# A change to a kernel

A Trainium2 kernel in Tile for eight cores. Each change is traced through the code before it is run; then its result is given, and at the end why.

## The inputs

From the reference program:

~~~python
D_MODEL = 1024
BATCH = 1
SEQ = 512
DEPTH = 2
N_EVEN = (DEPTH + 1) // 2
N_ODD = DEPTH // 2
GDN_HEAD_DIM = 128
GDN_WIDTH = D_MODEL // 2
GDN_HEADS = GDN_WIDTH // GDN_HEAD_DIM
CONV_K = 4
CHUNK = 64
S5_WIDTH = D_MODEL - GDN_WIDTH
S5_GROUP = 16
S5_GROUPS = S5_WIDTH // S5_GROUP
S5_STATE = 64
SB_HEAD_DIM = 128
SB_HEADS = D_MODEL // SB_HEAD_DIM
QBLOCK = 128
FFN_HIDDEN = -(-8 * D_MODEL // (3 * 256)) * 256
EVEN_IN = 4 * GDN_WIDTH + 2 * GDN_HEADS + S5_WIDTH
NORM_EPS = 1e-6
kernel_name = "hybrid_gdn_s5_stickbreak_adaln"
~~~

## The kernel

This version passes the check below. Parts that the changes do not touch are left out, as marked.

~~~python
import math
import numpy as np
import ml_dtypes
import concourse.bass as bass
import concourse.tile as tile
from concourse import mybir
BF = mybir.dt.bfloat16
F32 = mybir.dt.float32
I32 = mybir.dt.int32
AF = mybir.ActivationFunctionType
ALU = mybir.AluOpType
GROUPS = [list(range(8))]
EPS = 1e-6
NEG = -30000.0
MAGIC = 12582912.0
TWO_PI = 6.2831845
ALL = ("core_a", "core_b", "hbm")
def input_shard_spec():
    return {
        "s5_lam_re": (None, ALL, None),
        "s5_lam_im": (None, ALL, None),
        "s5_log_dt": (None, ALL),
# ... lines 23 to 32 left out
def _constants():
# ... lines 34 to 63 left out
    sgn = np.where(i < 64, 1.0, -1.0)
    cols = [
        ("jth", np.tile(jth, (128, 1))),
        ("jma", np.tile(jma, (128, 1))),
# ... lines 68 to 74 left out
        ("cidx", np.tile(np.arange(128.0), (128, 1))),
# ... lines 76 to 83 left out
def kernel(tc, ins, outs, dbg=None):
    nc = tc.nc
    out = outs[0]
    V, S, G, T, D = nc.vector, nc.scalar, nc.gpsimd, nc.tensor, nc.sync
    pid = nc.sync.partition_id()
    def bc(ap, axis, n):
        a = ap.unsqueeze(axis)
        shape = list(a.shape)
        shape[axis] = n
        return a.broadcast_to(shape)
# ... lines 94 to 97 left out
    with ExitStack() as st:
        ET = mybir.EngineType
        stM = ExitStack()
        st.enter_context(stM)
        stM.enter_context(tc.manual_schedule(engines={ET.PE, ET.Activation, ET.DVE, ET.Pool, ET.SP}))
        wp = st.enter_context(tc.sbuf_pool(name="wp", bufs=1))
        per = st.enter_context(tc.sbuf_pool(name="per", bufs=1))
# ... lines 105 to 114 left out
        def ps(dt=F32, shape=None):
            cnt[0] += 1
            return pp.tile(shape or [128, 512 if dt == F32 else 1024], dt, tag="ps", name=f"ps{cnt[0]}")
        def psb(dt=F32, shape=None):
            cnt[0] += 1
            return pb.tile(shape or [128, 512 if dt == F32 else 1024], dt, tag="pb", name=f"pb{cnt[0]}")
        def sb(shape, dt, name, pool=None, tag=None):
            return (pool or cur[0]).tile(shape, dt, name=name, **({"tag": tag} if tag else {}))
        def tap(name, a):
            if dbg is not None and name in dbg:
                D.dma_start(out=dbg[name], in_=a)
        pidg = nc.gpsimd.partition_id()
        tiny = wp.tile([1, 2], F32, name="tiny")
        V.memset(tiny[:], 1.0)
        def preload(fn):
            S.activation(tiny[:, 1:2], tiny[:, 0:1], fn)
        cvec = pA.tile([128, 8], BF, name="cvec")
        cb = wp.tile(list(cb_np.shape), BF, name="cb")
        xall = pA0.tile([128, 4, 1024], BF, name="xall")
        cf = wp.tile(list(cf_np.shape), F32, name="cf")
        adab = pA.tile([1, 1536], BF, name="adab")
        vst = pA.tile([42, 128], BF, name="vst")
        vlam = pA.tile([8, 128], BF, name="vlam")
        lrow = pA.tile([1, 6], BF, name="lrow")
        cvt = pA.tile([4, 384], BF, name="cvt")
        adas = ins["ada_w"].rearrange("l (p k) n -> l p k n", p=128)
        ada0 = pA0.tile([128, 8, 256], BF, name="ada0")
        W = pA0.tile([128, 8, 130], BF, name="W")
        hw = ins["hy_w_in"][0].rearrange("(k p) n -> p k n", p=128)
        cw = ins["hy_conv_w"][0]
        D.dma_start(out=cvec[:], in_=ins["c"][0].rearrange("(p k) -> p k", p=128))
        D.dma_start(out=lrow[:, 0:4], in_=ins["s5_log_dt"][0:1, :])
        D.dma_start(out=lrow[:, 4:5], in_=ins["hy_a_log"][0:1, :])
        D.dma_start(out=lrow[:, 5:6], in_=ins["hy_dt_bias"][0:1, :])
        S.dma_start(out=cb[:, 0:640], in_=cb_d[:, 0:640])
        S.dma_start(out=cf[:], in_=cf_d[:])
        D.dma_start(out=xall[:, 0:2, :], in_=ins["x"][0, 0:256, :].rearrange("(t p) d -> p t d", p=128))
        S.dma_start(out=xall[:, 2:4, :], in_=ins["x"][0, 256:512, :].rearrange("(t p) d -> p t d", p=128))
        D.dma_start(out=ada0[:], in_=adas[0][:, :, bass.ds(pid * 256, 256)])
        D.dma_start(out=adab[:, 0:256], in_=ins["ada_b"][0:1, bass.ds(pid * 256, 256)])
        D.dma_start(out=W[:, :, 128:129], in_=hw[:, :, bass.ds(pid // 2 + 2048, 1)])
        D.dma_start(out=W[:, :, 129:130], in_=hw[:, :, bass.ds(pid // 2 + 2052, 1)])
        D.dma_start(out=W[:, :, 0:128], in_=hw[:, :, bass.ds((pid // 2) * 128 + 512, 128)])
        V.memset(vst[:], 0.0)
        V.memset(cvt[:, 320:384], 0.0)
        G.dma_start(out=vst[0:16, :], in_=ins["norm_mix_w"].rearrange("l (k p) -> (l k) p", p=128))
        G.dma_start(out=cvt[:, 0:256].rearrange("j (s c) -> j s c", s=2), in_=cw[:, 0:1024].rearrange("j (s c) -> j s c", s=2)[:, :, bass.ds((pidg // 2) * 128, 128)])
        G.dma_start(out=cvt[:, 256:320], in_=cw[:, bass.ds(pidg * 64 + 1024, 64)])
        G.dma_start(out=vlam[0:4, :].rearrange("p (s c) -> p s c", s=2), in_=bc(ins["s5_lam_re"][0], 1, 2))
        G.dma_start(out=vlam[4:8, :].rearrange("p (s c) -> p s c", s=2), in_=bc(ins["s5_lam_im"][0], 1, 2))
        def cB(n):
            o, w = offb[n]
            return cb[:, o:o + w]
        def cF(n):
            o, w = offf[n]
            return cf[:, o:o + w]
        qd = sb([128, 2, 4, 640], BF, "qd")
        pj = sb([128, 2, 4, 128], BF, "pj")
        p0d = sb([128, 640], BF, "p0d")
        wd = sb([128, 4, 128], BF, "wd")
        a0 = sb([128, 8, 128], BF, "a0", per)
        us = sb([128, 4, 128], BF, "us")
        usm = sb([128, 4, 512], BF, "usm")
# ... lines 178 to 181 left out
        glu = wp.tile([128, 8, 576], BF, name="glu")
        glub = wp.tile([1, 576], BF, name="glub")
# ... lines 184 to 186 left out
        def zero(a):
            G.memset(a.bitcast(F32), 0.0)
        ident = cB("ident")
        cm = wp.tile([128, 512], F32, name="cm")
        MO = {"ones": 0, "incl": 128, "strict": 256, "halfsum": 384}
        def cM(n):
            return cm[:, MO[n]:MO[n] + 128]
        G.tensor_copy(out=cm[:], in_=cb[:, 128:640])
# ... lines 195 to 197 left out
        cact = pA.tile([128, 8], BF, name="cact")
        ctan = pA.tile([128, 8], F32, name="ctan")
        preload(AF.Tanh)
        S.activation(ctan[:], cvec[:], AF.Tanh, scale=0.5)
        V.tensor_scalar(out=ctan[:], in0=ctan[:], scalar1=0.5, scalar2=0.5, op0=ALU.mult, op1=ALU.add)
        V.tensor_tensor(out=cact[:], in0=ctan[:], in1=cvec[:], op=ALU.mult)
        def mvcol(p, j, wt, c0, boff):
            for k in range(8):
                T.matmul(p[:, j:j + 1], lhsT=wt[:, k, c0:c0 + 128], rhs=cact[:, k:k + 1], start=k == 0, stop=False)
            T.matmul(p[:, j:j + 1], lhsT=adab[:, boff:boff + 128], rhs=cB("ones")[0:1, 0:1], start=False, stop=True)
        def broadcast(dst, src, **kw):
            with tc.collective(replica_groups=GROUPS, shared_outs=[dst], sems=1) as cc:
                (r,) = cc.sems
                n = cc.remote_dma_broadcast_einops(dst, src, remote_sem=r, **kw)
                cc.wait_inc(r, n, acquire=[dst])
        ssx = sb([128, 4], F32, "ssx")
        rn = sb([128, 2, 512], F32, "rn", pA0)
# ... lines 215 to 217 left out
        pwarm = ps()
        T.matmul(pwarm[:, 0:6], lhsT=cB("ones")[0:1, :], rhs=lrow[:], start=True, stop=True)
        v5 = sb([128, 6], F32, "v5")
        V.tensor_copy(out=v5[:], in_=pwarm[:, 0:6])
        dtb = v5[:, 5:6]
        dt4 = sb([128, 5], F32, "dt4")
        S.activation(dt4[:], v5[:, 0:5], AF.Exp)
        def warm(n, w=512):
            for i in range(n):
                T.matmul(pwarm[:, 0:w], lhsT=ident, rhs=cb[:, 0:w], start=True, stop=True)
        def sqx(t):
            if t % 2 == 0:
                S.activation(junk, xall[:, t, :], AF.Square, accum_out=ssx[:, t:t + 1])
            else:
                V.scalar_tensor_tensor(out=junk2, in0=xall[:, t, :], scalar=1.0, in1=xall[:, t, :], op0=ALU.mult, op1=ALU.mult, accum_out=ssx[:, t:t + 1])
        warm(3)
        sqx(1)
        sqx(0)
        preload(AF.Abs_reciprocal_sqrt)
        sqx(3)
        sqx(2)
# ... lines 239 to 250 left out
        W2 = pA0.tile([128, 8, 320], BF, name="W2")
# ... lines 252 to 257 left out
        D.dma_start(out=W2[:, :, 0:128], in_=hw[:, :, bass.ds((pid // 2) * 128, 128)])
        D.dma_start(out=W2[:, :, 128:192], in_=hw[:, :, bass.ds(pid * 64 + 1024, 64)])
        D.dma_start(out=W2[:, :, 192:256], in_=hw[:, :, bass.ds(pid * 64 + 2056, 64)])
        D.dma_start(out=W2[:, :, 256:320], in_=hw[:, :, bass.ds(pid * 64 + 1536, 64)])
        D.dma_start(out=cb[:, 640:], in_=cb_d[:, 640:])
# ... lines 263 to 265 left out
        for s_ in range(3):
            T.matmul(pnm[:, 8 + s_ * 4:12 + s_ * 4], lhsT=cvt[:, s_ * 128:(s_ + 1) * 128], rhs=ident[0:4, 0:4], start=True, stop=True)
        vcv = sb([128, 28], F32, "vcv")
        V.tensor_copy(out=vcv[:], in_=pnm[:, 0:28])
        lre, lim = vcv[:, 20:24], vcv[:, 24:28]
# ... lines 271 to 275 left out
        V.scalar_tensor_tensor(out=sA[:], in0=mod0f[:, 8:16], scalar=1.0, in1=vcv[:, 0:8], op0=ALU.add, op1=ALU.mult)
# ... lines 277 to 287 left out
        ada1 = pA.tile([128, 8, 512], BF, name="ada1")
        ada2 = pA.tile([128, 8, 768], BF, name="ada2")
        cst = pA.tile([128, 128], BF, name="cst")
        b64 = pA.tile([64, 2, 4, 16], BF, name="b64")
        D.dma_start(out=cst[0:64, :].rearrange("p (s c) -> p s c", s=2), in_=bc(ins["s5_c_re"][0].rearrange("g h p -> (g h) p"), 1, 2))
        D.dma_start(out=cst[64:128, :].rearrange("p (s c) -> p s c", s=2), in_=bc(ins["s5_c_im"][0].rearrange("g h p -> (g h) p"), 1, 2))
        D.dma_start(out=b64[:, 0], in_=ins["s5_b_re"][0].rearrange("g p h -> p g h"))
        D.dma_start(out=b64[:, 1], in_=ins["s5_b_im"][0].rearrange("g p h -> p g h"))
        D.dma_start(out=vst[40:41, 0:64], in_=ins["hy_head_norm_w"][0:1, :])
        D.dma_start(out=vst[41:42, 64:128], in_=ins["s5_d"][0:1, :])
        D.dma_start(out=vst[16:32, :], in_=ins["norm_ffn_w"].rearrange("l (k p) -> (l k) p", p=128))
        D.dma_start(out=vst[32:40, :], in_=ins["final_norm_w"].rearrange("(k p) -> k p", p=128))
        D.dma_start(out=adab[:, 256:768], in_=ins["ada_b"][0:1, bass.ds(pid * 512 + 2048, 512)])
        D.dma_start(out=adab[:, 768:1536], in_=ins["ada_b"][1:2, bass.ds(pid * 768, 768)])
        D.dma_start(out=ada1[:], in_=adas[0][:, :, bass.ds(pid * 512 + 2048, 512)])
        D.dma_start(out=ada2[:], in_=adas[1][:, :, bass.ds(pid * 768, 768)])
        D.dma_start(out=glu[64:128, :, 64:576], in_=ins["s5_glu_w"][0].rearrange("(r p) n -> p r n", p=64))
        D.dma_start(out=glub[:, 64:576], in_=ins["s5_glu_b"][0:1, :])
        wo0 = wp.tile([128, 8, 1024], BF, name="wo0")
        D.dma_start(out=wo0[0:64], in_=ins["hy_w_out"][0, 0:512, :].rearrange("(r p) n -> p r n", p=64))
        D.dma_start(out=wo0[64:128], in_=ins["hy_w_out"][0, 512:1024, :].rearrange("(r p) n -> p r n", p=64))
        xo = wp.tile([128, 512], BF, name="xo")
# ... lines 310 to 314 left out
        def load_ffn(l, wp):
            wi = wp.tile([128, 8, 704], BF, name=f"fi{l}")
            src = ins["ffn_w_in"][l].rearrange("(k p) n -> p k n", p=128)
            D.dma_start(out=wi[:, :, 0:352], in_=src[:, :, bass.ds(pid * 352, 352)])
            D.dma_start(out=wi[:, :, 352:704], in_=src[:, :, bass.ds(pid * 352 + 2816, 352)])
            wo = wp.tile([128, 3, 1024], BF, name=f"fo{l}")
            for m, (a, n) in enumerate(((0, 128), (128, 128), (256, 96))):
                D.dma_start(out=wo[0:n, m, :], in_=ins["ffn_w_out"][l, a:a + n, :])
            return wi, wo
        fw0 = load_ffn(0, wp)
        sbw = wp.tile([128, 8, 384], BF, name="sbw")
# ... lines 326 to 328 left out
        def proj(w, c0, m=128):
            p = ps()
            for k in range(8):
                T.matmul(p[0:m, :], lhsT=w[:, k, c0:c0 + m], rhs=hn0[:, k, :], start=k == 0, stop=k == 7)
            return p
        def conv(pre, m, base):
            p = ps()
            for j in range(4):
                T.matmul(p[0:m, :], lhsT=dg[0:m, base + j, 0:m], rhs=pre[:, j:j + 512], start=j == 0, stop=j == 3)
            return p
# ... lines 339 to 345 left out
        V.tensor_copy(out=kpre[:, 3:515], in_=pk[:])
        gg = sb([128, 4], F32, "gg")
        S.activation(gg[:], pabv[:, 1, :], AF.Softplus, bias=dtb)
        def frac(dst, src, tmp, eng=V):
            eng.tensor_scalar(out=tmp, in0=src, scalar1=MAGIC, scalar2=None, op0=ALU.add)
            eng.scalar_tensor_tensor(out=dst, in0=tmp, scalar=-MAGIC, in1=src, op0=ALU.add, op1=ALU.subtract)
        V.tensor_scalar(out=gg[:], in0=gg[:], scalar1=dt4[:, 4:5], scalar2=-1.0, op0=ALU.mult, op1=ALU.mult)
        tap("gg", gg[:])
        sgg = sb([128, 4, 128], F32, "sgg")
        NS = 15
# ... lines 356 to 360 left out
        mag = sb([128, NS, 4], F32, "mag")
        angf, angtf = ang[:].rearrange("p a b -> p (a b)"), angt[:].rearrange("p a b -> p (a b)")
        V.tensor_tensor(out=aa[:], in0=lre, in1=dt4[:, 0:4], op=ALU.mult)
        V.tensor_tensor(out=mag[:], in0=bc(cF("jma"), 2, 4), in1=bc(aa[:], 1, NS), op=ALU.mult)
        thh = sb([128, 4], F32, "thh")
        V.scalar_tensor_tensor(out=th[:], in0=lim, scalar=-1.0 / (2 * math.pi), in1=dt4[:, 0:4], op0=ALU.mult, op1=ALU.mult)
        frac(th[:], th[:], tm4[:])
        V.tensor_tensor(out=ang[:], in0=bc(cF("jth"), 2, 4), in1=bc(th[:], 1, NS), op=ALU.mult)
        V.tensor_tensor(out=ang[:], in0=ang[:], in1=bc(cF("bias"), 2, 4), op=ALU.add)
# ... lines 370 to 373 left out
        tr = sb([128, NS, 4], F32, "tr")
# ... lines 375 to 378 left out
        rot = sb([128, 2, 4, 128], F32, "rot")
# ... lines 380 to 409 left out
        def l2n(i):
            S.activation(rn[:, i, :], pl2[i][:], AF.Abs_reciprocal_sqrt, scale=(1.0, 128.0)[i], bias=cF(("eps", "eps128")[i]))
            V.tensor_tensor(out=kqh[:, i, :], in0=kq[:, i, :], in1=rn[:, i, :], op=ALU.mult)
# ... lines 413 to 472 left out
        st.enter_context(stG)
        cur[0] = stG.enter_context(tc.sbuf_pool(name="pG", bufs=1, reuse_waits="tile"))
        def mm4(lhs, rhs, ident_rhs=None, w=128):
            p = ps()
            for t in range(4):
                sl = slice(t * w, (t + 1) * w)
                T.matmul(p[:, sl], lhsT=lhs[:, t, :], rhs=rhs[:, t, :], start=True, stop=ident_rhs is None)
                if ident_rhs is not None:
                    T.matmul(p[:, sl], lhsT=ident, rhs=ident_rhs[:, t, :], start=False, stop=True)
            return p[:].rearrange(f3, t=4)
        ntile = [0]
        def ev(eng, p):
            ntile[0] += 1
            o = cur[0].tile([128, 4, 128], BF, tag="nm", bufs=9, name=f"nm{ntile[0]}")
            if eng is S:
                S.copy(o[:], p)
            else:
                V.tensor_copy(out=o[:], in_=p)
            return o
# ... lines 492 to 495 left out
        x2 = ev(S, mm4(b2T, x1, x1))
        b4 = ev(V, mm4(b2T, b2))
        b4T = ev(S, mm4(b2, b2T))
        x4 = ev(V, mm4(b4T, x2, x2))
        b8T = ev(S, mm4(b4, b4T))
        x8 = ev(V, mm4(b8T, x4, x4))
        pkq = ps()
# ... lines 503 to 525 left out
        px = ps(BF)
# ... lines 527 to 531 left out
        def applyY(lhs, y, add, name):
            o = sb([128, 4, 192], BF, name)
            for hh in range(2):
                p = ps()
                for u in range(2):
                    t = hh * 2 + u
                    sl = slice(u * 192, (u + 1) * 192)
                    T.matmul(p[:, sl], lhsT=lhs[:, t, :], rhs=y[:, t, :], start=True, stop=not add)
                    if add:
                        T.matmul(p[:, sl], lhsT=ident, rhs=y[:, t, :], start=False, stop=True)
                src = p[:, 0:384].rearrange(f3, t=2)
                if hh == 0:
                    V.tensor_copy(out=o[:, 0:2, :], in_=src)
                else:
                    S.copy(o[:, 2:4, :], src)
            return o
        y1 = applyY(n1T, y0, True, "y1")
        n4T = ev(V, mm4(n2, n2T))
        y2 = applyY(n2T, y1, True, "y2")
        y3 = applyY(n4T, y2, True, "y3")
        y4 = applyY(x8T, y3, False, "y4")
        tap("y4", y4[:])
        vec = sb([128, 42], F32, "vec", per)
        p = psb()
        T.matmul(p[:, 0:42], lhsT=vst[:], rhs=ident[0:42, 0:42], start=True, stop=True)
        V.tensor_copy(out=vec[:], in_=p[:, 0:42])
        V.tensor_scalar(out=gz[:], in0=gz[:], scalar1=vec[0:64, 40:41], scalar2=None, op0=ALU.mult)
# ... lines 559 to 595 left out
        w1 = sb([128, 8, 4], F32, "w1")
        bst = sb([128, 2, 4, 16], F32, "bst")
        cc_ = sb([128, 2, 4, 16], F32, "cc_")
        bb = sb([128, 2, 4, 16], F32, "bb")
        bt = sb([128, 4, 16], F32, "bt")
        mg4 = sb([128, 4, 128], F32, "mg4")
        pt = sb([128, 2, 4, 4, 16], F32, "pt")
        vt = sb([128, 2, 4, 128], BF, "vt")
        rq = sb([128, 5, 4, 16], BF, "rq")
        qt = sb([128, 2, 5, 4, 16], F32, "qt")
        nm = {}
        def diag(v, t):
            return qd[:, v, t, 64:640].rearrange("p (g x) -> p g x", x=144)[:, :, 0:16]
        def outer(dst, a, b):
            n = a.shape[1]
            for j in range(n):
                G.tensor_tensor(out=dst[:, j], in0=bc(a[:, j], 2, 16), in1=b, op=ALU.mult)
        def s5stepsb():
            p = psb()
            T.matmul(p[:, 128:256], lhsT=cst[:], rhs=ident, start=True, stop=True)
            b64f = b64[:].rearrange("p a g h -> p (a g h)")
            T.matmul(p[0:64, 256:384], lhsT=ident[0:64, 0:64], rhs=b64f, start=True, stop=True)
            T.matmul(p[64:128, 256:384], lhsT=ident[0:64, 0:64], rhs=b64f, start=True, stop=True)
            V.tensor_scalar(out=cc_[:].rearrange("p a g h -> p (a g h)"), in0=p[:, 128:256], scalar1=cF("sgn"), scalar2=None, op0=ALU.mult)
            V.tensor_copy(out=bst[:].rearrange("p a g h -> p (a g h)"), in_=p[:, 256:384])
            G.tensor_tensor(out=tr[:], in0=tr[:], in1=mag[:], op=ALU.mult)
            nre, nim = w1[:, 0], tr[:, 11]
            G.tensor_scalar(out=w1[:, 0], in0=mag[:, 14], scalar1=1.0, scalar2=None, op0=ALU.add)
            G.tensor_tensor(out=w1[:, 0], in0=w1[:, 0], in1=thh[:], op=ALU.mult)
            G.tensor_tensor(out=w1[:, 0], in0=w1[:, 0], in1=tr[:, 10], op=ALU.mult)
            G.tensor_tensor(out=w1[:, 1], in0=tr[:, 12], in1=tr[:, 12], op=ALU.mult)
            G.tensor_scalar(out=w1[:, 1], in0=w1[:, 1], scalar1=-2.0, scalar2=None, op0=ALU.mult)
            G.tensor_tensor(out=w1[:, 0], in0=w1[:, 0], in1=w1[:, 1], op=ALU.add)
            G.tensor_tensor(out=w1[:, 2], in0=lre, in1=lre, op=ALU.mult)
            G.tensor_tensor(out=w1[:, 3], in0=lim, in1=lim, op=ALU.mult)
            G.tensor_tensor(out=w1[:, 2], in0=w1[:, 2], in1=w1[:, 3], op=ALU.add)
            V.reciprocal(w1[:, 2], w1[:, 2])
            G.tensor_tensor(out=w1[:, 4], in0=nre, in1=lre, op=ALU.mult)
            G.tensor_tensor(out=w1[:, 5], in0=nim, in1=lim, op=ALU.mult)
            G.tensor_tensor(out=w1[:, 4], in0=w1[:, 4], in1=w1[:, 5], op=ALU.add)
            G.tensor_tensor(out=w1[:, 4], in0=w1[:, 4], in1=w1[:, 2], op=ALU.mult)
            G.tensor_tensor(out=w1[:, 6], in0=nim, in1=lre, op=ALU.mult)
            G.tensor_tensor(out=w1[:, 7], in0=nre, in1=lim, op=ALU.mult)
            G.tensor_tensor(out=w1[:, 6], in0=w1[:, 6], in1=w1[:, 7], op=ALU.subtract)
            G.tensor_tensor(out=w1[:, 6], in0=w1[:, 6], in1=w1[:, 2], op=ALU.mult)
            fre, fim = bc(w1[:, 4], 2, 16), bc(w1[:, 6], 2, 16)
            G.tensor_tensor(out=bb[:, 0], in0=fre, in1=bst[:, 0], op=ALU.mult)
            G.tensor_tensor(out=bt[:], in0=fim, in1=bst[:, 1], op=ALU.mult)
            G.tensor_tensor(out=bb[:, 0], in0=bb[:, 0], in1=bt[:], op=ALU.subtract)
            G.tensor_tensor(out=bb[:, 1], in0=fre, in1=bst[:, 1], op=ALU.mult)
            G.tensor_tensor(out=bt[:], in0=fim, in1=bst[:, 0], op=ALU.mult)
            G.tensor_tensor(out=bb[:, 1], in0=bb[:, 1], in1=bt[:], op=ALU.add)
            for v in range(2):
                x1, x2 = (bb[:, 0], bb[:, 1]) if v == 0 else (bb[:, 1], bb[:, 0])
                outer(pt[:, 0], tr[:, 0:4], x1)
                outer(pt[:, 1], tr[:, 5:9], x2)
                G.tensor_tensor(out=pj[:, v, :, 64:128], in0=pt[:, 0].rearrange("p j g h -> p j (g h)"), in1=pt[:, 1].rearrange("p j g h -> p j (g h)"), op=ALU.subtract if v == 0 else ALU.add)
            G.tensor_copy(out=p0d[:, 64:640].rearrange("p (g x) -> p g x", x=144)[:, :, 0:16], in_=pj[:, 0, 0, 64:128].rearrange("p (g h) -> p g h", g=4))
            outer(qt[:, 0], tr[:, 0:5], cc_[:, 0])
            outer(qt[:, 1], tr[:, 5:10], cc_[:, 1])
            G.tensor_tensor(out=rq[:], in0=qt[:, 0], in1=qt[:, 1], op=ALU.subtract)
            outer(qt[:, 0, 0:4], tr[:, 1:5], cc_[:, 1])
            outer(qt[:, 1, 0:4], tr[:, 6:10], cc_[:, 0])
            for t in range(4):
                G.tensor_copy(out=diag(0, t), in_=rq[:, t + 1])
                V.scalar_tensor_tensor(out=diag(1, t), in0=qt[:, 0, t], scalar=-1.0, in1=qt[:, 1, t], op0=ALU.mult, op1=ALU.subtract)
            yield 0
            for g in range(4):
                V.tensor_scalar(out=usm[:, g, :], in0=us[:].rearrange("p s c -> p (s c)"), scalar1=cF("gm")[:, g:g + 1], scalar2=None, op0=ALU.mult)
            V.tensor_copy(out=mg4[:], in_=bc(mag[:, 13, :], 2, 128))
            V.memset(mg4[:, :, 0:1], 0.0)
            yield 1
            for v in range(2):
                p = psb(BF)
                for j in range(4):
                    T.transpose(p[:, j * 128:(j + 1) * 128], pj[:, v, j, :], ident)
                S.copy(vt[:, v].rearrange("p j s -> p (j s)"), p[:, 0:512])
                yield 1
            for v in range(2):
                nm["pv", v] = p = psb()
                for g in range(4):
                    for s_ in range(4):
                        T.matmul(p[:, g * 128:(g + 1) * 128], lhsT=vt[:, v, 3 - s_, :], rhs=usm[:, g, s_ * 128:(s_ + 1) * 128], start=s_ == 0, stop=s_ == 3)
                if v == 0:
                    yield 1
            r0, r1 = rot[:, 0].rearrange("p g c -> p (g c)"), rot[:, 1].rearrange("p g c -> p (g c)")
            sv = sb([128, 512], F32, "sv")
            sv2 = sb([128, 512], F32, "sv2")
            V.tensor_tensor(out=sv[:], in0=nm["pv", 0][:], in1=r0, op=ALU.mult)
            V.tensor_tensor(out=sv2[:], in0=nm["pv", 1][:], in1=r1, op=ALU.mult)
            G.tensor_tensor(out=sv[:], in0=sv[:], in1=sv2[:], op=ALU.add)
            yield 1
            p = psb()
            pw = p[:, 0:256].rearrange("p (d c) -> p d c", d=4)
            for g in range(4):
                T.matmul(pw[:, :, g * 16:(g + 1) * 16], lhsT=p0d[:, g * 128:(g + 1) * 128], rhs=rq[:, 0:4, g, :], start=True, stop=True)
            V.tensor_copy(out=wd[64:128, :, 64:128], in_=pw[64:128])
            tap("wd", wd[:])
            yield 1
            sc = sb([128, 512], F32, "sc")
            V.tensor_tensor_scan(out=sc[:], data0=mg4[:].rearrange("p g c -> p (g c)"), data1=sv[:], initial=0.0, op0=ALU.mult, op1=ALU.add)
            xs = sb([128, 2, 4, 128], BF, "xs")
            G.tensor_tensor(out=xs[:, 0].rearrange("p g c -> p (g c)"), in0=sc[:], in1=r0, op=ALU.mult)
            G.tensor_tensor(out=xs[:, 1].rearrange("p g c -> p (g c)"), in0=sc[:], in1=r1, op=ALU.mult)
            yield 1
            yield 1
            py = psb()
            for t in range(4):
                T.matmul(py[:, t * 128:(t + 1) * 128], lhsT=wd[:, 0, :], rhs=us[:, t, :], start=True, stop=False)
                for d in range(1, t + 1):
                    T.matmul(py[:, t * 128:(t + 1) * 128], lhsT=wd[:, d, :], rhs=us[:, t - d, :], start=False, stop=False)
                for v in range(2):
                    for g in range(4):
                        T.matmul(py[:, t * 128 + 1:(t + 1) * 128], lhsT=qd[:, v, t, g * 128:(g + 1) * 128], rhs=xs[:, v, g, 0:127], start=False, stop=v == 1 and g == 3)
                if t == 1:
                    yield 1
            ysk = sb([128, 512], F32, "ysk")
            V.scalar_tensor_tensor(out=ysk[64:128, :], in0=us[64:128].rearrange("p s c -> p (s c)"), scalar=vec[64:128, 41:42], in1=py[64:128, :], op0=ALU.mult, op1=ALU.add)
            tap("ysk", ysk[64:128, :])
            yield 1
            for s_ in range(4):
                S.activation(
                    a0[64:128, :, 0:64].rearrange("p s (t a b) -> p b t s a", t=4, b=4)[:, s_],
                    ysk[64:128, s_ * 128:(s_ + 1) * 128].rearrange("p (t s a) -> p t s a", t=4, s=8),
                    AF.Gelu_apprx_tanh,
                )
            yield 1
        steps = s5stepsb()
        m1 = sb([128, 10], F32, "m1", per)
        mod1 = sb([128, 8, 10], F32, "mod1", per)
        def mvstepsb():
            for i in range(5):
                pm1 = psb()
                for j in (2 * i, 2 * i + 1):
                    if j < 4:
                        mvcol(pm1, j % 2, ada1, j * 128, 256 + j * 128)
                    else:
                        mvcol(pm1, j % 2, ada2, (j - 4) * 128, 768 + (j - 4) * 128)
                V.tensor_copy(out=m1[:, 2 * i:2 * i + 2], in_=pm1[:, 0:2])
                yield
        mvs = mvstepsb()
        steps = s5stepsb()
        def bg(mv=True):
            next(steps, None)
            if mv:
                next(mvs, None)
        for _ in steps:
            pass
        for _ in mvs:
            pass
        broadcast(mod1[:], m1[:], repeat="R p f -> S p R f")
# ... lines 747 to 802 left out
        stA.close()
        pB = st.enter_context(tc.sbuf_pool(name="pB", bufs=1, reuse_waits="tile"))
        cur[0] = pB
        wo1 = pB.tile([128, 8, 1024], BF, name="wo1")
        D.dma_start(out=wo1[:], in_=ins["sb_w_out"][0].rearrange("(r p) n -> p r n", p=128))
        fw1 = load_ffn(1, pB)
        def outproj(wpad, wo):
            p = ps()
            for r in range(8):
                for hf in range(2):
                    o = r * 128 + (0 if hf == 1 else 16)
                    T.matmul(p[:], lhsT=wpad[:, o:o + 128], rhs=wo[:, r, hf * 512:(hf + 1) * 512], start=r == 0 and hf == 0, stop=r == 7 and hf == 1)
            return p
        def residual(p, gi, hprev, name):
            h = sb([128, 512], F32, name, per)
            V.tensor_tensor(out=h[:], in0=p[:], in1=gB[:, gi, :], op=ALU.mult)
            V.tensor_tensor(out=h[:], in0=h[:], in1=hprev, op=ALU.add)
            tap(name, h[:])
            return h
        nn = [0]
        def rstd(h):
            nn[0] += 1
            jk = sm.tile([128, 512], BF, name="rj")
            preload(AF.Abs_reciprocal_sqrt)
            s1 = sm.tile([128, 1], F32, name="rs1")
            S.activation(jk[:], h[:], AF.Square, accum_out=s1[:])
            p = ps()
            T.matmul(p[:, 0:1], lhsT=cM("halfsum"), rhs=s1[:], start=True, stop=True)
            r = sm.tile([128, 1], F32, name="rs3")
            S.activation(r[:], p[:, 0:1], AF.Abs_reciprocal_sqrt, scale=1.0 / 1024, bias=cF("eps"))
            return r
# ... lines 834 to 856 left out
        def ffn(full, wi, wo, name):
# ... lines 858 to 872 left out
            for m in range(3):
                n = mdim[m]
                sg = sm.tile([128, 512], BF, name="sg")
# ... lines 876 to 914 left out
        def fk(k):
            return full[k // 4][:, k % 4]
        def qkproj(j):
            p = ps()
            for k in range(8):
                T.matmul(p[:], lhsT=sbw[:, k, j * 128:(j + 1) * 128], rhs=fk(k).rearrange("p s (t q) -> p t s q", q=16), start=k == 0, stop=k == 7)
            return p
# ... lines 922 to 998 left out
~~~

## The check

Each version is built for the chip and then run in the instruction-level simulator with its race detector on. The run must end, and the outputs must be finite and agree with the reference within bounds. A version can fail by a data race, a semaphore race, a deadlock, NaN or inf, wrong values, a read of memory that it has not written, or a refusal by the build. The simulator fills memory that was never written with NaN and refuses most reads of bytes that still belong to an earlier tile. Tile gives a tile its slot at its first write; tiles of one tag take their slots in the order in which the code first writes them, while other ready work may be reordered; a deadlock over slots is found when the kernel is built. The race detector takes semaphore waits and drains, with what follows from them, as order. Queue order serves between TensorE's matmuls and transposes, except in the row-tile case below; on another engine it does not order a compute instruction's write after an earlier compute instruction's read, whatever the distance. It also counts as data races, when nothing orders them, two engines on one PSUM bank and 32-partition quadrant, reads included; two matmuls from different row tiles of one tiling mode into one bank and quadrant; and two Pool instructions in which different Q7 cores both read or both write the same 16 partitions, the cores being counted from each operand's start partition. A wait on an engine's compute instruction covers its earlier compute instructions. Most reads of SBUF or PSUM bytes last written under another tensor's name are refused, padding included.

## Change 1, to the kernel above

~~~diff
--- before.py
+++ after.py
@@ -150,8 +150,8 @@
         S.dma_start(out=cf[:], in_=cf_d[:])
         D.dma_start(out=xall[:, 0:2, :], in_=ins["x"][0, 0:256, :].rearrange("(t p) d -> p t d", p=128))
         S.dma_start(out=xall[:, 2:4, :], in_=ins["x"][0, 256:512, :].rearrange("(t p) d -> p t d", p=128))
+        D.dma_start(out=adab[:, 0:256], in_=ins["ada_b"][0:1, bass.ds(pid * 256, 256)])
         D.dma_start(out=ada0[:], in_=adas[0][:, :, bass.ds(pid * 256, 256)])
-        D.dma_start(out=adab[:, 0:256], in_=ins["ada_b"][0:1, bass.ds(pid * 256, 256)])
         D.dma_start(out=W[:, :, 128:129], in_=hw[:, :, bass.ds(pid // 2 + 2048, 1)])
         D.dma_start(out=W[:, :, 129:130], in_=hw[:, :, bass.ds(pid // 2 + 2052, 1)])
         D.dma_start(out=W[:, :, 0:128], in_=hw[:, :, bass.ds((pid // 2) * 128 + 512, 128)])
@@ -216,12 +216,6 @@
         rsx = sb([128, 4], F32, "rsx")
         dgx = sb([128, 4, 128], BF, "dgx", pA0)
         pwarm = ps()
-        T.matmul(pwarm[:, 0:6], lhsT=cB("ones")[0:1, :], rhs=lrow[:], start=True, stop=True)
-        v5 = sb([128, 6], F32, "v5")
-        V.tensor_copy(out=v5[:], in_=pwarm[:, 0:6])
-        dtb = v5[:, 5:6]
-        dt4 = sb([128, 5], F32, "dt4")
-        S.activation(dt4[:], v5[:, 0:5], AF.Exp)
         def warm(n, w=512):
             for i in range(n):
                 T.matmul(pwarm[:, 0:w], lhsT=ident, rhs=cb[:, 0:w], start=True, stop=True)
@@ -230,12 +224,17 @@
                 S.activation(junk, xall[:, t, :], AF.Square, accum_out=ssx[:, t:t + 1])
             else:
                 V.scalar_tensor_tensor(out=junk2, in0=xall[:, t, :], scalar=1.0, in1=xall[:, t, :], op0=ALU.mult, op1=ALU.mult, accum_out=ssx[:, t:t + 1])
-        warm(3)
+        sqx(3)
+        sqx(2)
+        T.matmul(pwarm[:, 0:6], lhsT=cB("ones")[0:1, :], rhs=lrow[:], start=True, stop=True)
+        v5 = sb([128, 6], F32, "v5")
+        V.tensor_copy(out=v5[:], in_=pwarm[:, 0:6])
+        dtb = v5[:, 5:6]
+        dt4 = sb([128, 5], F32, "dt4")
+        S.activation(dt4[:], v5[:, 0:5], AF.Exp)
+        preload(AF.Abs_reciprocal_sqrt)
         sqx(1)
         sqx(0)
-        preload(AF.Abs_reciprocal_sqrt)
-        sqx(3)
-        sqx(2)
         warm(7)
         m0 = sb([128, 2], F32, "m0")
         pm0 = ps()
@@ -472,6 +471,159 @@
         stG = ExitStack()
         st.enter_context(stG)
         cur[0] = stG.enter_context(tc.sbuf_pool(name="pG", bufs=1, reuse_waits="tile"))
+        stN = ExitStack()
+        st.enter_context(stN)
+        stN.enter_context(tc.manual_schedule(engines={ET.PE, ET.Activation, ET.DVE, ET.Pool}))
+        w1 = sb([128, 8, 4], F32, "w1")
+        bst = sb([128, 2, 4, 16], F32, "bst")
+        cc_ = sb([128, 2, 4, 16], F32, "cc_")
+        bb = sb([128, 2, 4, 16], F32, "bb")
+        bt = sb([128, 4, 16], F32, "bt")
+        mg4 = sb([128, 4, 128], F32, "mg4")
+        pt = sb([128, 2, 4, 4, 16], F32, "pt")
+        vt = sb([128, 2, 4, 128], BF, "vt")
+        rq = sb([128, 5, 4, 16], BF, "rq")
+        qt = sb([128, 2, 5, 4, 16], F32, "qt")
+        vec = sb([128, 42], F32, "vec", per)
+        m1 = sb([128, 10], F32, "m1", per)
+        mod1 = sb([128, 8, 10], F32, "mod1", per)
+        sv = sb([128, 512], F32, "sv")
+        sv2 = sb([128, 512], F32, "sv2")
+        sc = sb([128, 512], F32, "sc")
+        xs = sb([128, 2, 4, 128], BF, "xs")
+        ysk = sb([128, 512], F32, "ysk")
+        r0, r1 = rot[:, 0].rearrange("p g c -> p (g c)"), rot[:, 1].rearrange("p g c -> p (g c)")
+        us2 = us[:].rearrange("p s c -> p (s c)")
+        def diag(v):
+            return qd[:, v, :, 64:640].rearrange("p t (g x) -> p t g x", x=144)[:, :, :, 0:16]
+        def outer(eng, dst, a, b):
+            eng.tensor_tensor(out=dst, in0=bc(a, 3, 16), in1=bc(b, 1, a.shape[1]), op=ALU.mult)
+        def mods(j0, j1):
+            pm1 = psb()
+            for j in range(j0, j1):
+                if j < 4:
+                    mvcol(pm1, j, ada1, j * 128, 256 + j * 128)
+                else:
+                    mvcol(pm1, j, ada2, (j - 4) * 128, 768 + (j - 4) * 128)
+            S.copy(m1[:, j0:j1], pm1[:, j0:j1])
+        def s5steps():
+            p = psb()
+            T.matmul(p[:, 0:42], lhsT=vst[:], rhs=ident[0:42, 0:42], start=True, stop=True)
+            T.matmul(p[:, 128:256], lhsT=cst[:], rhs=ident, start=True, stop=True)
+            b64f = b64[:].rearrange("p a g h -> p (a g h)")
+            T.matmul(p[0:64, 256:384], lhsT=ident[0:64, 0:64], rhs=b64f, start=True, stop=True)
+            T.matmul(p[64:128, 256:384], lhsT=ident[0:64, 0:64], rhs=b64f, start=True, stop=True)
+            S.copy(vec[:], p[:, 0:42])
+            S.activation(cc_[:].rearrange("p a g h -> p (a g h)"), p[:, 128:256], AF.Copy, scale=cF("sgn"))
+            S.copy(bst[:].rearrange("p a g h -> p (a g h)"), p[:, 256:384])
+            nre, nim = w1[:, 0], tr[:, 11]
+            G.tensor_tensor(out=w1[:, 2], in0=lre, in1=lre, op=ALU.mult)
+            G.tensor_tensor(out=w1[:, 3], in0=lim, in1=lim, op=ALU.mult)
+            G.tensor_tensor(out=w1[:, 2], in0=w1[:, 2], in1=w1[:, 3], op=ALU.add)
+            V.reciprocal(w1[:, 2], w1[:, 2])
+            G.tensor_tensor(out=tr[:], in0=tr[:], in1=mag[:], op=ALU.mult)
+            G.tensor_scalar(out=w1[:, 0], in0=mag[:, 14], scalar1=1.0, scalar2=None, op0=ALU.add)
+            G.tensor_tensor(out=w1[:, 0], in0=w1[:, 0], in1=thh[:], op=ALU.mult)
+            G.tensor_tensor(out=w1[:, 0], in0=w1[:, 0], in1=tr[:, 10], op=ALU.mult)
+            G.tensor_tensor(out=w1[:, 1], in0=tr[:, 12], in1=tr[:, 12], op=ALU.mult)
+            G.tensor_scalar(out=w1[:, 1], in0=w1[:, 1], scalar1=-2.0, scalar2=None, op0=ALU.mult)
+            G.tensor_tensor(out=w1[:, 0], in0=w1[:, 0], in1=w1[:, 1], op=ALU.add)
+            G.tensor_tensor(out=w1[:, 4], in0=nre, in1=lre, op=ALU.mult)
+            G.tensor_tensor(out=w1[:, 5], in0=nim, in1=lim, op=ALU.mult)
+            G.tensor_tensor(out=w1[:, 6], in0=nim, in1=lre, op=ALU.mult)
+            G.tensor_tensor(out=w1[:, 7], in0=nre, in1=lim, op=ALU.mult)
+            G.tensor_tensor(out=w1[:, 4], in0=w1[:, 4], in1=w1[:, 5], op=ALU.add)
+            G.tensor_tensor(out=w1[:, 6], in0=w1[:, 6], in1=w1[:, 7], op=ALU.subtract)
+            G.tensor_tensor(out=w1[:, 4], in0=w1[:, 4], in1=w1[:, 2], op=ALU.mult)
+            G.tensor_tensor(out=w1[:, 6], in0=w1[:, 6], in1=w1[:, 2], op=ALU.mult)
+            fre, fim = bc(w1[:, 4], 2, 16), bc(w1[:, 6], 2, 16)
+            G.tensor_tensor(out=bb[:, 0], in0=fre, in1=bst[:, 0], op=ALU.mult)
+            G.tensor_tensor(out=bt[:], in0=fim, in1=bst[:, 1], op=ALU.mult)
+            G.tensor_tensor(out=bb[:, 0], in0=bb[:, 0], in1=bt[:], op=ALU.subtract)
+            G.tensor_tensor(out=bb[:, 1], in0=fre, in1=bst[:, 1], op=ALU.mult)
+            G.tensor_tensor(out=bt[:], in0=fim, in1=bst[:, 0], op=ALU.mult)
+            G.tensor_tensor(out=bb[:, 1], in0=bb[:, 1], in1=bt[:], op=ALU.add)
+            for v in range(2):
+                outer(G, pt[:, 0], tr[:, 0:4], bb[:, v])
+                outer(G, pt[:, 1], tr[:, 5:9], bb[:, 1 - v])
+                G.tensor_tensor(out=pj[:, v, :, 64:128], in0=pt[:, 0].rearrange("p j g h -> p j (g h)"), in1=pt[:, 1].rearrange("p j g h -> p j (g h)"), op=ALU.subtract if v == 0 else ALU.add)
+                if v == 0:
+                    G.tensor_copy(out=p0d[:, 64:640].rearrange("p (g x) -> p g x", x=144)[:, :, 0:16], in_=pj[:, 0, 0, 64:128].rearrange("p (g h) -> p g h", g=4))
+            yield
+            for g in range(4):
+                V.tensor_scalar(out=usm[:, g, :], in0=us2, scalar1=cF("gm")[:, g:g + 1], scalar2=None, op0=ALU.mult)
+            mods(0, 2)
+            yield
+            outer(V, qt[:, 0], tr[:, 0:5], cc_[:, 0])
+            outer(V, qt[:, 1], tr[:, 5:10], cc_[:, 1])
+            mods(2, 4)
+            yield
+            V.tensor_tensor(out=rq[:], in0=qt[:, 0], in1=qt[:, 1], op=ALU.subtract)
+            V.tensor_copy(out=diag(0), in_=rq[:, 1:5])
+            V.tensor_copy(out=mg4[:], in_=bc(mag[:, 13, :], 2, 128))
+            V.memset(mg4[:, :, 0:1], 0.0)
+            mods(4, 6)
+            yield
+            outer(V, qt[:, 0, 0:4], tr[:, 1:5], cc_[:, 1])
+            outer(V, qt[:, 1, 0:4], tr[:, 6:10], cc_[:, 0])
+            V.scalar_tensor_tensor(out=diag(1), in0=qt[:, 0, 0:4], scalar=-1.0, in1=qt[:, 1, 0:4], op0=ALU.mult, op1=ALU.subtract)
+            mods(6, 8)
+            yield
+            mods(8, 10)
+            broadcast(mod1[:], m1[:], repeat="R p f -> S p R f")
+            yield
+            for v in range(2):
+                p = psb(BF)
+                for j in range(4):
+                    T.transpose(p[:, j * 128:(j + 1) * 128], pj[:, v, j, :], ident)
+                S.copy(vt[:, v].rearrange("p j s -> p (j s)"), p[:, 0:512])
+            V.tensor_scalar(out=gz[:], in0=gz[:], scalar1=vec[0:64, 40:41], scalar2=None, op0=ALU.mult)
+            yield
+            pvs = []
+            for v in range(2):
+                p = psb()
+                pvs.append(p)
+                for g in range(4):
+                    for s_ in range(4):
+                        T.matmul(p[:, g * 128:(g + 1) * 128], lhsT=vt[:, v, 3 - s_, :], rhs=usm[:, g, s_ * 128:(s_ + 1) * 128], start=s_ == 0, stop=s_ == 3)
+                if v == 0:
+                    yield
+            V.tensor_tensor(out=sv[:], in0=pvs[0][:], in1=r0, op=ALU.mult)
+            V.tensor_tensor(out=sv2[:], in0=pvs[1][:], in1=r1, op=ALU.mult)
+            V.tensor_tensor(out=sv[:], in0=sv[:], in1=sv2[:], op=ALU.add)
+            yield
+            V.tensor_tensor_scan(out=sc[:], data0=mg4[:].rearrange("p g c -> p (g c)"), data1=sv[:], initial=0.0, op0=ALU.mult, op1=ALU.add)
+            p = psb()
+            pw = p[:, 0:256].rearrange("p (d c) -> p d c", d=4)
+            for g in range(4):
+                T.matmul(pw[:, :, g * 16:(g + 1) * 16], lhsT=p0d[:, g * 128:(g + 1) * 128], rhs=rq[:, 0:4, g, :], start=True, stop=True)
+            S.copy(wd[64:128, :, 64:128], pw[64:128])
+            yield
+            G.tensor_tensor(out=xs[:, 0].rearrange("p g c -> p (g c)"), in0=sc[:], in1=r0, op=ALU.mult)
+            V.tensor_tensor(out=xs[:, 1].rearrange("p g c -> p (g c)"), in0=sc[:], in1=r1, op=ALU.mult)
+            py = psb()
+            for t in range(4):
+                T.matmul(py[:, t * 128:(t + 1) * 128], lhsT=wd[:, 0, :], rhs=us[:, t, :], start=True, stop=False)
+                for d in range(1, t + 1):
+                    T.matmul(py[:, t * 128:(t + 1) * 128], lhsT=wd[:, d, :], rhs=us[:, t - d, :], start=False, stop=False)
+                for v in (1, 0):
+                    for g in range(4):
+                        T.matmul(py[:, t * 128 + 1:(t + 1) * 128], lhsT=qd[:, v, t, g * 128:(g + 1) * 128], rhs=xs[:, v, g, 0:127], start=False, stop=v == 0 and g == 3)
+                if t == 1:
+                    yield
+            V.scalar_tensor_tensor(out=ysk[64:128, :], in0=us2[64:128], scalar=vec[64:128, 41:42], in1=py[64:128, :], op0=ALU.mult, op1=ALU.add)
+            tap("ysk", ysk[64:128, :])
+            for s_ in range(4):
+                S.activation(
+                    a0[64:128, :, 0:64].rearrange("p s (t a b) -> p b t s a", t=4, b=4)[:, s_],
+                    ysk[64:128, s_ * 128:(s_ + 1) * 128].rearrange("p (t s a) -> p t s a", t=4, s=8),
+                    AF.Gelu_apprx_tanh,
+                )
+            yield
+        steps = s5steps()
+        def bg():
+            next(steps, None)
+        bg()
         def mm4(lhs, rhs, ident_rhs=None, w=128):
             p = ps()
             for t in range(4):
@@ -493,12 +645,16 @@
         V.tensor_tensor(out=x1[:], in0=bd[:], in1=bc(ident, 1, 4), op=ALU.add)
         b2 = ev(S, mm4(bdT, bd))
         b2T = ev(V, mm4(bd, bdT))
+        bg()
         x2 = ev(S, mm4(b2T, x1, x1))
         b4 = ev(V, mm4(b2T, b2))
         b4T = ev(S, mm4(b2, b2T))
+        bg()
         x4 = ev(V, mm4(b4T, x2, x2))
         b8T = ev(S, mm4(b4, b4T))
+        bg()
         x8 = ev(V, mm4(b8T, x4, x4))
+        bg()
         pkq = ps()
         for t in range(4):
             sl = slice(t * 128, (t + 1) * 128)
@@ -523,12 +679,14 @@
         V.tensor_tensor(out=qdec[:], in0=qh.rearrange(f3, t=4), in1=egb[:], op=ALU.mult)
         n1 = ev(S, mm4(boT, x8))
         n1T = ev(V, mm4(x8, boT))
+        bg()
         px = ps(BF)
         for t in range(4):
             T.transpose(px[:, t * 128:(t + 1) * 128], x8[:, t, :], ident)
         x8T = ev(S, px[:, 0:512].rearrange(f3, t=4))
         n2 = ev(V, mm4(n1T, n1))
         n2T = ev(S, mm4(n1, n1T))
+        bg()
         def applyY(lhs, y, add, name):
             o = sb([128, 4, 192], BF, name)
             for hh in range(2):
@@ -546,16 +704,16 @@
                     S.copy(o[:, 2:4, :], src)
             return o
         y1 = applyY(n1T, y0, True, "y1")
+        bg()
         n4T = ev(V, mm4(n2, n2T))
+        bg()
         y2 = applyY(n2T, y1, True, "y2")
+        bg()
         y3 = applyY(n4T, y2, True, "y3")
+        bg()
         y4 = applyY(x8T, y3, False, "y4")
         tap("y4", y4[:])
-        vec = sb([128, 42], F32, "vec", per)
-        p = psb()
-        T.matmul(p[:, 0:42], lhsT=vst[:], rhs=ident[0:42, 0:42], start=True, stop=True)
-        V.tensor_copy(out=vec[:], in_=p[:, 0:42])
-        V.tensor_scalar(out=gz[:], in0=gz[:], scalar1=vec[0:64, 40:41], scalar2=None, op0=ALU.mult)
+        bg()
         pz4 = ps()
         for t in range(4):
             T.matmul(pz4[:, t * 128:(t + 1) * 128], lhsT=y4[:, t, 64:192], rhs=at[:, t, :], start=True, stop=True)
@@ -593,157 +751,9 @@
         pss = ps()
         T.matmul(pss[0:64, :], lhsT=cB("ones")[0:64, 0:64], rhs=osq[:], start=True, stop=True)
         V.tensor_copy(out=a0[0:64, :, 64:128].rearrange("p s (t q) -> p t s q", q=16), in_=pss[0:64, :].rearrange(core_o, t=4, s=8))
-        w1 = sb([128, 8, 4], F32, "w1")
-        bst = sb([128, 2, 4, 16], F32, "bst")
-        cc_ = sb([128, 2, 4, 16], F32, "cc_")
-        bb = sb([128, 2, 4, 16], F32, "bb")
-        bt = sb([128, 4, 16], F32, "bt")
-        mg4 = sb([128, 4, 128], F32, "mg4")
-        pt = sb([128, 2, 4, 4, 16], F32, "pt")
-        vt = sb([128, 2, 4, 128], BF, "vt")
-        rq = sb([128, 5, 4, 16], BF, "rq")
-        qt = sb([128, 2, 5, 4, 16], F32, "qt")
-        nm = {}
-        def diag(v, t):
-            return qd[:, v, t, 64:640].rearrange("p (g x) -> p g x", x=144)[:, :, 0:16]
-        def outer(dst, a, b):
-            n = a.shape[1]
-            for j in range(n):
-                G.tensor_tensor(out=dst[:, j], in0=bc(a[:, j], 2, 16), in1=b, op=ALU.mult)
-        def s5stepsb():
-            p = psb()
-            T.matmul(p[:, 128:256], lhsT=cst[:], rhs=ident, start=True, stop=True)
-            b64f = b64[:].rearrange("p a g h -> p (a g h)")
-            T.matmul(p[0:64, 256:384], lhsT=ident[0:64, 0:64], rhs=b64f, start=True, stop=True)
-            T.matmul(p[64:128, 256:384], lhsT=ident[0:64, 0:64], rhs=b64f, start=True, stop=True)
-            V.tensor_scalar(out=cc_[:].rearrange("p a g h -> p (a g h)"), in0=p[:, 128:256], scalar1=cF("sgn"), scalar2=None, op0=ALU.mult)
-            V.tensor_copy(out=bst[:].rearrange("p a g h -> p (a g h)"), in_=p[:, 256:384])
-            G.tensor_tensor(out=tr[:], in0=tr[:], in1=mag[:], op=ALU.mult)
-            nre, nim = w1[:, 0], tr[:, 11]
-            G.tensor_scalar(out=w1[:, 0], in0=mag[:, 14], scalar1=1.0, scalar2=None, op0=ALU.add)
-            G.tensor_tensor(out=w1[:, 0], in0=w1[:, 0], in1=thh[:], op=ALU.mult)
-            G.tensor_tensor(out=w1[:, 0], in0=w1[:, 0], in1=tr[:, 10], op=ALU.mult)
-            G.tensor_tensor(out=w1[:, 1], in0=tr[:, 12], in1=tr[:, 12], op=ALU.mult)
-            G.tensor_scalar(out=w1[:, 1], in0=w1[:, 1], scalar1=-2.0, scalar2=None, op0=ALU.mult)
-            G.tensor_tensor(out=w1[:, 0], in0=w1[:, 0], in1=w1[:, 1], op=ALU.add)
-            G.tensor_tensor(out=w1[:, 2], in0=lre, in1=lre, op=ALU.mult)
-            G.tensor_tensor(out=w1[:, 3], in0=lim, in1=lim, op=ALU.mult)
-            G.tensor_tensor(out=w1[:, 2], in0=w1[:, 2], in1=w1[:, 3], op=ALU.add)
-            V.reciprocal(w1[:, 2], w1[:, 2])
-            G.tensor_tensor(out=w1[:, 4], in0=nre, in1=lre, op=ALU.mult)
-            G.tensor_tensor(out=w1[:, 5], in0=nim, in1=lim, op=ALU.mult)
-            G.tensor_tensor(out=w1[:, 4], in0=w1[:, 4], in1=w1[:, 5], op=ALU.add)
-            G.tensor_tensor(out=w1[:, 4], in0=w1[:, 4], in1=w1[:, 2], op=ALU.mult)
-            G.tensor_tensor(out=w1[:, 6], in0=nim, in1=lre, op=ALU.mult)
-            G.tensor_tensor(out=w1[:, 7], in0=nre, in1=lim, op=ALU.mult)
-            G.tensor_tensor(out=w1[:, 6], in0=w1[:, 6], in1=w1[:, 7], op=ALU.subtract)
-            G.tensor_tensor(out=w1[:, 6], in0=w1[:, 6], in1=w1[:, 2], op=ALU.mult)
-            fre, fim = bc(w1[:, 4], 2, 16), bc(w1[:, 6], 2, 16)
-            G.tensor_tensor(out=bb[:, 0], in0=fre, in1=bst[:, 0], op=ALU.mult)
-            G.tensor_tensor(out=bt[:], in0=fim, in1=bst[:, 1], op=ALU.mult)
-            G.tensor_tensor(out=bb[:, 0], in0=bb[:, 0], in1=bt[:], op=ALU.subtract)
-            G.tensor_tensor(out=bb[:, 1], in0=fre, in1=bst[:, 1], op=ALU.mult)
-            G.tensor_tensor(out=bt[:], in0=fim, in1=bst[:, 0], op=ALU.mult)
-            G.tensor_tensor(out=bb[:, 1], in0=bb[:, 1], in1=bt[:], op=ALU.add)
-            for v in range(2):
-                x1, x2 = (bb[:, 0], bb[:, 1]) if v == 0 else (bb[:, 1], bb[:, 0])
-                outer(pt[:, 0], tr[:, 0:4], x1)
-                outer(pt[:, 1], tr[:, 5:9], x2)
-                G.tensor_tensor(out=pj[:, v, :, 64:128], in0=pt[:, 0].rearrange("p j g h -> p j (g h)"), in1=pt[:, 1].rearrange("p j g h -> p j (g h)"), op=ALU.subtract if v == 0 else ALU.add)
-            G.tensor_copy(out=p0d[:, 64:640].rearrange("p (g x) -> p g x", x=144)[:, :, 0:16], in_=pj[:, 0, 0, 64:128].rearrange("p (g h) -> p g h", g=4))
-            outer(qt[:, 0], tr[:, 0:5], cc_[:, 0])
-            outer(qt[:, 1], tr[:, 5:10], cc_[:, 1])
-            G.tensor_tensor(out=rq[:], in0=qt[:, 0], in1=qt[:, 1], op=ALU.subtract)
-            outer(qt[:, 0, 0:4], tr[:, 1:5], cc_[:, 1])
-            outer(qt[:, 1, 0:4], tr[:, 6:10], cc_[:, 0])
-            for t in range(4):
-                G.tensor_copy(out=diag(0, t), in_=rq[:, t + 1])
-                V.scalar_tensor_tensor(out=diag(1, t), in0=qt[:, 0, t], scalar=-1.0, in1=qt[:, 1, t], op0=ALU.mult, op1=ALU.subtract)
-            yield 0
-            for g in range(4):
-                V.tensor_scalar(out=usm[:, g, :], in0=us[:].rearrange("p s c -> p (s c)"), scalar1=cF("gm")[:, g:g + 1], scalar2=None, op0=ALU.mult)
-            V.tensor_copy(out=mg4[:], in_=bc(mag[:, 13, :], 2, 128))
-            V.memset(mg4[:, :, 0:1], 0.0)
-            yield 1
-            for v in range(2):
-                p = psb(BF)
-                for j in range(4):
-                    T.transpose(p[:, j * 128:(j + 1) * 128], pj[:, v, j, :], ident)
-                S.copy(vt[:, v].rearrange("p j s -> p (j s)"), p[:, 0:512])
-                yield 1
-            for v in range(2):
-                nm["pv", v] = p = psb()
-                for g in range(4):
-                    for s_ in range(4):
-                        T.matmul(p[:, g * 128:(g + 1) * 128], lhsT=vt[:, v, 3 - s_, :], rhs=usm[:, g, s_ * 128:(s_ + 1) * 128], start=s_ == 0, stop=s_ == 3)
-                if v == 0:
-                    yield 1
-            r0, r1 = rot[:, 0].rearrange("p g c -> p (g c)"), rot[:, 1].rearrange("p g c -> p (g c)")
-            sv = sb([128, 512], F32, "sv")
-            sv2 = sb([128, 512], F32, "sv2")
-            V.tensor_tensor(out=sv[:], in0=nm["pv", 0][:], in1=r0, op=ALU.mult)
-            V.tensor_tensor(out=sv2[:], in0=nm["pv", 1][:], in1=r1, op=ALU.mult)
-            G.tensor_tensor(out=sv[:], in0=sv[:], in1=sv2[:], op=ALU.add)
-            yield 1
-            p = psb()
-            pw = p[:, 0:256].rearrange("p (d c) -> p d c", d=4)
-            for g in range(4):
-                T.matmul(pw[:, :, g * 16:(g + 1) * 16], lhsT=p0d[:, g * 128:(g + 1) * 128], rhs=rq[:, 0:4, g, :], start=True, stop=True)
-            V.tensor_copy(out=wd[64:128, :, 64:128], in_=pw[64:128])
-            tap("wd", wd[:])
-            yield 1
-            sc = sb([128, 512], F32, "sc")
-            V.tensor_tensor_scan(out=sc[:], data0=mg4[:].rearrange("p g c -> p (g c)"), data1=sv[:], initial=0.0, op0=ALU.mult, op1=ALU.add)
-            xs = sb([128, 2, 4, 128], BF, "xs")
-            G.tensor_tensor(out=xs[:, 0].rearrange("p g c -> p (g c)"), in0=sc[:], in1=r0, op=ALU.mult)
-            G.tensor_tensor(out=xs[:, 1].rearrange("p g c -> p (g c)"), in0=sc[:], in1=r1, op=ALU.mult)
-            yield 1
-            yield 1
-            py = psb()
-            for t in range(4):
-                T.matmul(py[:, t * 128:(t + 1) * 128], lhsT=wd[:, 0, :], rhs=us[:, t, :], start=True, stop=False)
-                for d in range(1, t + 1):
-                    T.matmul(py[:, t * 128:(t + 1) * 128], lhsT=wd[:, d, :], rhs=us[:, t - d, :], start=False, stop=False)
-                for v in range(2):
-                    for g in range(4):
-                        T.matmul(py[:, t * 128 + 1:(t + 1) * 128], lhsT=qd[:, v, t, g * 128:(g + 1) * 128], rhs=xs[:, v, g, 0:127], start=False, stop=v == 1 and g == 3)
-                if t == 1:
-                    yield 1
-            ysk = sb([128, 512], F32, "ysk")
-            V.scalar_tensor_tensor(out=ysk[64:128, :], in0=us[64:128].rearrange("p s c -> p (s c)"), scalar=vec[64:128, 41:42], in1=py[64:128, :], op0=ALU.mult, op1=ALU.add)
-            tap("ysk", ysk[64:128, :])
-            yield 1
-            for s_ in range(4):
-                S.activation(
-                    a0[64:128, :, 0:64].rearrange("p s (t a b) -> p b t s a", t=4, b=4)[:, s_],
-                    ysk[64:128, s_ * 128:(s_ + 1) * 128].rearrange("p (t s a) -> p t s a", t=4, s=8),
-                    AF.Gelu_apprx_tanh,
-                )
-            yield 1
-        steps = s5stepsb()
-        m1 = sb([128, 10], F32, "m1", per)
-        mod1 = sb([128, 8, 10], F32, "mod1", per)
-        def mvstepsb():
-            for i in range(5):
-                pm1 = psb()
-                for j in (2 * i, 2 * i + 1):
-                    if j < 4:
-                        mvcol(pm1, j % 2, ada1, j * 128, 256 + j * 128)
-                    else:
-                        mvcol(pm1, j % 2, ada2, (j - 4) * 128, 768 + (j - 4) * 128)
-                V.tensor_copy(out=m1[:, 2 * i:2 * i + 2], in_=pm1[:, 0:2])
-                yield
-        mvs = mvstepsb()
-        steps = s5stepsb()
-        def bg(mv=True):
-            next(steps, None)
-            if mv:
-                next(mvs, None)
         for _ in steps:
             pass
-        for _ in mvs:
-            pass
-        broadcast(mod1[:], m1[:], repeat="R p f -> S p R f")
+        stN.close()
         e0 = sb([128, 8, 128], BF, "e0", per)
         broadcast(e0[:], a0[:], rearrange="R p S f -> S p R f")
         tap("e0", e0[:])
~~~

### Trace

1. The diff, hunk by hunk.
   - Loads: the `adab[:, 0:256]` DMA moves ahead of the `ada0` DMA on the SP queue.
   - Start: `warm(3)` goes, and the `pwarm[:, 0:6]` matmul, `v5` and `dt4` move behind `sqx(3)` and `sqx(2)`.
   - After `stG`: a new `stN` manual schedule (PE, Activation, DVE, Pool) opens. The S5 tiles are created there, with `vec`, `m1`, `mod1` in `per`. `diag` and `outer` become three-free-dim forms, and `mods` and `s5steps` replace `mvstepsb` and `s5stepsb`.
   - Twelve `bg()` calls are interleaved with the chunk solve. The `vec` and `gz` lines move into `s5steps`.
   - The old block is removed. The rest of the generator is drained, then `stN.close()`, then the `e0` broadcast.

2. Loads. The two DMAs write different tiles from different inputs. Does a reader rely on their order? Tile waits per tile, so neither order exposes a byte. This closes.

3. Start. `ssx` columns 3, 2, 1, 0 are each still written once. On V the order is `sqx(3)`, `v5` copy, `sqx(1)`; on S it is `sqx(2)`, Exp, preload, `sqx(0)`. Does `warm(7)` overwrite `pwarm[:, 0:6]` before V has read it? The copy precedes it in code and the tile is tracked, so PE waits. `pwarm` is first written by the 6-column matmul, and only those six columns are read by `v5`. `dtb` and `dt4` are still defined before their printed uses.

4. New names and first reads. `cst`, `b64`, `adab`, `ada1` and `ada2` are all written by DMAs printed above `load_ffn`, the `vst` rows by DMAs and the memset of `vst`, and `pA` stays open to `stA.close()`. `lre`, `lim` lie in `vcv`, written earlier. The writers of `tr`, `thh`, `rot`, `us` and `gz` are partly in left-out lines. The printed removal puts the old reads of these later, but no printed line shows a writer inside the gap now crossed. `vec`, `cc_`, `bst` are written by S from one `psb` tile before G or V reads them.

5. First PSUM tile. Column ranges are 0:42, 128:256 and 256:384 of one bank, each matmul with `start=True`. Does a later start destroy an earlier result? The Trainium skill's PSUM page states that `first_mm` clears bits and not data, and none of these accumulates afterwards. The two 64-row matmuls both take `ident[0:64, 0:64]` and `b64f`, both from partition 0, so they share a row tile and differ in column tile. `vst` also starts at row 0. All three readers are on S, so two engines never read that bank together.

6. `mods`. Trip `mods(0, 2)`: columns 0 and 1, `adab` 256:384 and 384:512. Trip `mods(4, 6)`: `ada2` columns 0 and 128, bias 768 and 896. Trip `mods(8, 10)`: `ada2` 512 and 640, bias 1280:1408 and 1408:1536, the end of `adab`. Each column finishes its 8+1 matmuls before the next start clears the bank's bits. The copy reads exactly the columns written, so all ten of `m1` are filled before the broadcast.

7. Shapes. `outer(G, pt[:, 0], tr[:, 0:4], bb[:, v])`: `a` becomes [128,4,4,16], `b` becomes [128,4,4,16] and `dst` is the same. With `v=1`, the pair is `bb[:, 1]` and `bb[:, 0]`, as the old `x1, x2`. `qt` uses n = 5, then 4. `diag(0)` has steps 640, 144, 1 over [4,4,16], three free dims, and `rq[:, 1:5]` matches it.
   Is `scalar_tensor_tensor` with a three-free-dim `diag(1)` output legal? `tensor_tensor` patterns have a stated dim count (three); for this instruction the Trainium skill does not say. The old form had two. This stays an open risk, not a finding.
   `S.activation(..., AF.Copy, scale=cF("sgn"))` uses a [128,1] scale; the ScalarE page allows per-partition pointers, and ScalarE reads PSUM.

8. Pool. Every G operand in `s5steps` starts at partition 0 and spans 128, so each core touches the same 16 partitions in successive instructions there. G never touches PSUM: `xs[:, 0]` comes from `sc` and `rot` in SBUF. V writes `xs[:, 1]`, disjoint bytes.

9. Reuse of `qt`. `rq` reads both halves at the fourth step; `outer` overwrites them at the fifth, same engine V. Queue order alone would not order the write after the read, but both accesses are of a tracked tile, so Tile supplies the wait. The same holds for in-place `tr`, `w1` and `sv`.

10. Slots and deadlock. Yields counted: S5 set-up, four `mods` steps, broadcast, `vt`, `pv` first half, `sv`, `wd`, `py` half, end: twelve. The `bg()` calls are also twelve: initial, b2T, b4T, b8T, x8, n1T, n2T, y1, n4T, y2, y3, y4.
    `pvs[0]` is held across one yield, with `pvs[1]` next; the old code also held two `pb` tiles. The main solve between them draws from `ps`. `py` is held alone across its yield.
    Does manual order create a cycle? Each tile's readers come in code before the allocation that needs its slot. For tag `nm` (9 slots), `n1T`, tenth of the printed sequence, needs `b2`, last read for `b4T`; `n4T` needs `b4T`, last read for `b8T`. Code order is therefore a valid order.

11. Broadcast. `mod1` is now sent before `vt`. Its source needs only work placed earlier, and all eight cores run the same sequence, so no peer waits on something behind its own wait. `e0` still follows it.

12. `py`. `for v in (1, 0)` ends at `v == 0 and g == 3`, which carries the stop. For t = 0 the first matmul writes columns 0:128 with a start, then columns 1:128 accumulate; t = 1 ends before the yield; t = 3 ends at 512. `diag(1)` is complete by the fifth step and `xs` is written before these matmuls. `wd` is copied by S at 64:128 and is used one step later.

13. Space. The S5 tiles sat in `pG` and `per` before too, with the same shapes, so growth is nil.

14. Weighing. No step reached a failure. The riskiest new access is `diag(1)` written as one three-dim operand, with the moved reads of `us` and `gz` next. For the data hazards the closing line is `V.tensor_tensor(out=rq[:], in0=qt[:, 0], in1=qt[:, 1], op=ALU.subtract)`, placed before the `qt` rewrite on tracked tiles. The forecast is a pass, with a build refusal as the main alternative.

Verdict before the run: it passes the check (chance of passing: 73 in 100).

### Result

The version was refused by the build.

~~~text
AssertionError: scalar_tensor_tensor: out lowers to [[5120, 128], [640, 4], [144, 4], [1, 16]], which has 3 free dimensions of more than one element; the compiler back end takes at most two besides the partition dimension (contiguous dimensions merge: slice or rearrange the operand so that they do, or issue one scalar_tensor_tensor per outer index) (the compiler back end: "ScalarTensorTensor instruction requires 2D or 3D inputs")
~~~

## Trying a fix

Step 7 of the trace raised this as an open risk and step 14 ranked it first: `diag(1)` as output of `V.scalar_tensor_tensor`. The message's [640, 4], [144, 4], [1, 16] are t, g and the 16 columns; none merge. One instruction per t leaves two; `diag(0)` is the output of `tensor_copy` and may stay.

~~~diff
--- before.py
+++ after.py
@@ -567,5 +567,6 @@
             outer(V, qt[:, 0, 0:4], tr[:, 1:5], cc_[:, 1])
             outer(V, qt[:, 1, 0:4], tr[:, 6:10], cc_[:, 0])
-            V.scalar_tensor_tensor(out=diag(1), in0=qt[:, 0, 0:4], scalar=-1.0, in1=qt[:, 1, 0:4], op0=ALU.mult, op1=ALU.subtract)
+            for t in range(4):
+                V.scalar_tensor_tensor(out=diag(1)[:, t], in0=qt[:, 0, t], scalar=-1.0, in1=qt[:, 1, t], op0=ALU.mult, op1=ALU.subtract)
             mods(6, 8)
             yield
~~~

Each output becomes [144, 4], [1, 16], the shape the old passing code used, and the `qt` inputs merge to 64 elements. The four writes cover the same bytes of `qd`. The build stopped here, so later lines are untested: the manual order with `psb` slots held across yields, the early `mod1` broadcast, and the moved reads of `us` and `gz`. Those hidden faults are the main risk; a pass is still more likely. Chance of passing: 72 in 100.

The patched version passed the check.

The run confirms that one `scalar_tensor_tensor` per `t` satisfies the build, and that `diag(0)` may keep its whole form in `tensor_copy`. The order, the slots, the early `mod1` broadcast and the moved reads of `us` and `gz`, which the forecast feared, passed together; none was tested alone, and the patched version was not run on a chip. The patch cures the fault and gives up only the fold of four instructions into one for `diag(1)`.

## Why change 1 failed

The compiler back end takes at most two free dimensions of more than one element for `scalar_tensor_tensor`, counted after contiguous ones merge. The rule comes from the message. The runs of 16 do not fill a group step, and the four group steps make 576, short of a `t` plane of 640, so nothing merges. Before the change, the loop over `t` left `diag(1, t)` with two free dimensions.

On a chip. The build refuses this version, so no program exists and nothing reaches a chip.

The trace in hindsight. Step 7 found the place and left it: "This stays an open risk, not a finding." It derived the steps 640, 144, 1 correctly, and the forecast still gave the pass 73. The printed code gave a warning: the passing kernel looped `for t in range(4)` round this instruction and a `G.tensor_copy`, and the change removed the loop. The loop returned for the first alone; the copy, now on V, passes with three free dimensions.

Step 12 says that `wd` is "used one step later" without testing its other columns, whose writers are not printed. Step 10's "tenth of the printed sequence" is right for the printed `ev` calls, but lines between them are left out, so which slot `n1T` reuses is not established. The refused build did not test step 9's reasoning on `qt`, and no race check ran on that version. The patched version, which keeps the same order between the reads and rewrites of `qt` and the same slots, passed.

To carry over. When a per-index loop round a `scalar_tensor_tensor` is folded into one instruction, write out each operand's [step, count] list, merge what is contiguous, and count the free dimensions against that instruction's own limit of two; that another instruction, here `tensor_copy`, passes with three does not carry over.
